# A change to a kernel

A Trainium2 kernel in Tile. Each change is traced through the code before it is run; then its result is given, and at the end why.

## The inputs

From the reference program:

~~~python
D_MODEL = 1024
BATCH = 1
SEQ = 1024
DEPTH = 1
D_MIX = D_MODEL
ATTN_HEADS = 4
QK_NOPE_DIM = 128
QK_ROPE_DIM = 64
QK_HEAD_DIM = QK_NOPE_DIM + QK_ROPE_DIM
V_HEAD_DIM = 128
ATTN_WIDTH = ATTN_HEADS * V_HEAD_DIM
Q_LORA_RANK = 256
KV_LORA_RANK = 128
ROPE_THETA = 10000.0
Q_BLOCK = 128
LRU_WIDTH = D_MIX - ATTN_WIDTH
LRU_HEADS = 4
LRU_BLOCK = LRU_WIDTH // LRU_HEADS
CONV_WIDTH = 4
LRU_C = 8.0
IN_SPLITS = [Q_LORA_RANK,
             Q_LORA_RANK + KV_LORA_RANK,
             Q_LORA_RANK + KV_LORA_RANK + QK_ROPE_DIM,
             Q_LORA_RANK + KV_LORA_RANK + QK_ROPE_DIM + LRU_WIDTH]
IN_PROJ_WIDTH = Q_LORA_RANK + KV_LORA_RANK + QK_ROPE_DIM + 2 * LRU_WIDTH
N_GROUPS = 4
EXPERTS_PER_GROUP = 8
N_EXPERTS = N_GROUPS * EXPERTS_PER_GROUP
TOP_K = 2
D_FF_EXPERT = 256
MOE_BLOCK = 128
EPS = 1e-6
kernel_name = 'hymba_mla_rglru_hmoe_adaln_layer'
~~~

The reference program's inputs, by name, type and shape:

~~~text
x: float32 [1, 1024, 1024]
c: float32 [1, 1024]
positions: int32 [1, 1024]
w_ada: float32 [1, 1024, 6144]
b_ada: float32 [1, 6144]
norm1_g: float32 [1, 1024]
w_in: float32 [1, 1024, 1472]
q_a_norm: float32 [1, 256]
w_q_b: float32 [1, 256, 768]
kv_a_norm: float32 [1, 128]
w_kv_b: float32 [1, 128, 1024]
q_norm: float32 [1, 192]
k_norm: float32 [1, 192]
conv_w: float32 [1, 4, 512]
conv_b: float32 [1, 512]
lru_wa: float32 [1, 4, 128, 128]
lru_ba: float32 [1, 512]
lru_wx: float32 [1, 4, 128, 128]
lru_bx: float32 [1, 512]
lru_lambda: float32 [1, 512]
attn_out_norm: float32 [1, 512]
lru_out_norm: float32 [1, 512]
w_out: float32 [1, 1024, 1024]
norm2_g: float32 [1, 1024]
w_router_group: float32 [1, 1024, 4]
b_router_group: float32 [1, 4]
w_router_expert: float32 [1, 1024, 32]
b_router_expert: float32 [1, 32]
w_gate: float32 [1, 32, 1024, 256]
w_up: float32 [1, 32, 1024, 256]
w_down: float32 [1, 32, 256, 1024]
~~~

## The kernel

This version passes the check below. Parts that the changes do not touch are left out, as marked.

~~~python
import numpy as np
from contextlib import ExitStack
import concourse.bass as bass
import concourse.tile as tile
from concourse import mybir
from concourse._compat import with_exitstack
from concourse.masks import make_identity
F32 = mybir.dt.float32
F32R = mybir.dt.float32r
BF = mybir.dt.bfloat16
I32 = mybir.dt.int32
U32 = mybir.dt.uint32
AF = mybir.ActivationFunctionType
OP = mybir.AluOpType
AX = mybir.AxisListType
PSUM = bass.MemoryType.PSUM
DRAM = bass.MemoryType.DRAM
D = 1024
S = 1024
NT = 8
# ... lines 21 to 27 stand in the diff
TWO_PI = 6.283185307179586
COLS = [("c", 8), ("n1g", 8), ("qa", 2), ("kva", 1), ("cw", 16), ("cb", 4), ("ba", 4), ("bx", 4),
        ("lam", 4), ("gq", 1), ("gk", 1), ("ao", 4), ("lo", 4), ("bada", 16), ("n2g", 8)]
COFF = {}
_o = 0
for _n, _w in COLS:
    COFF[_n] = (_o, _w)
    _o += _w
# ... lines 36 to 50 left out
GRP = [list(range(16 + 4 * g, 20 + 4 * g)) for g in range(4)]
UNITS = [(0, 0), (1, 0), (2, 0), (2, 1), (2, 2), GRP[0], (3, 0), (3, 1), (3, 2), GRP[1], (4, 0), (4, 1), (5, 0), (6, 0),
# ... lines 53 to 56 left out
def drain(g):
    for _ in g:
        pass
def merge(*gs):
    live = [[iter(g), n, 0] for g, n in gs]
    while live:
        m = min(live, key=lambda r: (r[2] + 1) / r[1])
        try:
            next(m[0])
            m[2] += 1
        except StopIteration:
            live.remove(m)
@with_exitstack
def layer(ctx, tc, A, out, dbg=None, stop=None):
    nc = tc.nc
# ... lines 72 to 77 stand in the diff
    ps = ctx.enter_context(tc.tile_pool(name="ps", bufs=1, space=PSUM))
    dram = ctx.enter_context(tc.tile_pool(name="dram", bufs=1, space=DRAM))
    def blk(name, dt=F32):
# ... lines 81 to 88 stand in the diff
    def dump(name, ap):
        if dbg is not None and name in dbg:
            SY.dma_start(dbg[name], ap)
    def rsq(o, ss, mul, eps, shape):
        x = smc.tile(shape, F32, name="rs_x")
        V.tensor_scalar(x, ss, mul, eps, op0=OP.mult, op1=OP.add)
        yield
        i = smc.tile(shape, I32, name="rs_i")
        V.tensor_scalar(i, x.bitcast(I32), 1, None, op0=OP.logical_shift_right)
        yield
        y = smc.tile(shape, F32, name="rs_y")
        V.tensor_scalar(y.bitcast(I32), i, -1, 0x5F3759DF, op0=OP.mult, op1=OP.add)
        yield
        t = smc.tile(shape, F32, name="rs_t")
        for it in range(3):
            V.tensor_mul(t, y, y)
            yield
            V.scalar_tensor_tensor(t, t, -0.5, x, op0=OP.mult, op1=OP.mult)
            yield
            V.scalar_tensor_tensor(o if it == 2 else y, t, 1.5, y, op0=OP.add, op1=OP.mult)
            yield
    def split(src, hi, lo, scale=None):
        if scale is None:
            SC.activation(hi, src, AF.Copy)
            V.tensor_sub(lo, src, hi)
        else:
            SC.activation(hi, src, AF.Copy, scale=scale)
            V.scalar_tensor_tensor(lo, src, scale, hi, op0=OP.mult, op1=OP.subtract)
    def mm3(o, lhi, llo, rhi, rlo, first, last):
        T.matmul(o, lhi, rhi, start=first, stop=False)
        T.matmul(o, lhi, rlo, start=False, stop=False)
        T.matmul(o, llo, rhi, start=False, stop=last)
    def t3(ap, t):
        return ap.rearrange("p (t f) -> p t f", t=t)
    col = const.tile([128, NCOL], F32, name="col")
    SY.dma_start(col, A["cols"])
    xs = []
    for t in range(NT):
        xt = blk("xt")
        SY.dma_start(xt, A["x"][t * 128:(t + 1) * 128, :])
        xs.append(xt)
    wada = []
    for k in range(8):
        for j in range(2):
            w = blk("wada")
            SY.dma_start(w, A["w_ada"][k * 128:(k + 1) * 128, j * 1024:(j + 1) * 1024])
            wada.append(w)
    row = const.tile([128, NROW], F32, name="row")
    SC.dma_start(row, bass.AP(tensor=A["rows"].tensor, offset=A["rows"].offset, ap=[[0, 128], [1, NROW]]))
    pos_i = const.tile([128, NT], I32, name="pos_i")
    SC.dma_start(pos_i, A["pos_c"])
# ... lines 140 to 154 left out
    V.tensor_scalar(tokm, tokc[:, :NT], -float(S), None, op0=OP.add)
# ... lines 156 to 159 left out
    ones_c = ones_f[:, 0:1]
# ... lines 161 to 163 left out
    V.tensor_scalar(mask, dif, 0.0, NEG, op0=OP.is_gt, op1=OP.mult)
# ... lines 165 to 177 left out
    sq = blk("sq")
    for hf in range(2):
        for j in range(4):
            SC.activation(sq, xs[hf * 4 + j], AF.Square, accum_out=ss8[:, hf * 4 + j:hf * 4 + j + 1])
        hs = slice(hf * 4, hf * 4 + 4)
        drain(rsq(iv8[:, hs], ss8[:, hs], 1.0 / D, EPS, [128, 4]))
# ... lines 184 to 186 left out
        for k in range(8):
            pt = bank("pt")
            for j in range(4):
                T.transpose(pt[:, j * 128:(j + 1) * 128], xs[hf * 4 + j][:, k * 128:(k + 1) * 128], ident)
            SC.activation(xT[k][:, hf * 512:hf * 512 + 512], pt, AF.Copy)
# ... lines 192 to 196 left out
    V.tensor_tensor(ang, posf[:, :, None].to_broadcast([128, NT, 32]),
                    RW("freq")[:, None, :].to_broadcast([128, NT, 32]), op=OP.mult)
    MAG = 12582912.0
    V.tensor_scalar(kk, ang, 1.0 / TWO_PI, MAG, op0=OP.mult, op1=OP.add)
    V.tensor_scalar(kk, kk, -MAG, None, op0=OP.add)
    V.tensor_scalar(kh, kk, MAG * 4096.0, None, op0=OP.add)
    V.tensor_scalar(kh, kh, -MAG * 4096.0, None, op0=OP.add)
    V.tensor_sub(kk, kk, kh)
# ... lines 205 to 214 stand in the diff
    V.tensor_scalar(ang, ang, PI, -PI, op0=OP.min, op1=OP.max)
    SC.activation(sin, ang, AF.Sin)
    V.scalar_tensor_tensor(ang, ang, -1.0, ang, op0=OP.mult, op1=OP.max)
    V.tensor_scalar(ang, ang, -1.0, TWO_PI / 4, op0=OP.mult, op1=OP.add)
# ... lines 219 to 225 stand in the diff
            g1 = RW(gn)[:, hf * 32:hf * 32 + 32][:, None, :].to_broadcast([128, NT, 32])
            V.tensor_mul(a[:, :, hf * 32:hf * 32 + 32], cos, g1)
            g2 = RW(gn)[:, 32 - hf * 32:64 - hf * 32][:, None, :].to_broadcast([128, NT, 32])
            V.scalar_tensor_tensor(b[:, :, hf * 32:hf * 32 + 32], sin, 1.0 if hf else -1.0, g2,
                                   op0=OP.mult, op1=OP.mult)
        tabs[nm] = (a, b)
    sp4 = const.tile([128, 4], F32, name="sp4")
    lx, le, ld, l2, lp = (const.tile([128, 4], F32, name=n) for n in ("lx", "le", "ld", "l2", "lp"))
    V.scalar_tensor_tensor(lx, C("lam"), -1.0, C("lam"), op0=OP.mult, op1=OP.max)
    SC.activation(le, lx, AF.Exp, scale=-1.0)
    V.tensor_scalar(ld, le, 2.0, None, op0=OP.add)
# ... lines 237 to 245 left out
    V.scalar_tensor_tensor(lp, lp, 2.0, lx, op0=OP.mult, op1=OP.add)
    V.tensor_scalar(sp4, lp, 4.0, None, op0=OP.mult)
    wraw, wsp, gws = {}, {}, {}
    def load_in(i):
        if i >= len(FT):
            return
        kind, j = FT[i]
        M = 64 if kind == "kr" else 128
        f0 = FCOL[kind] + j * 128
        w = blk("win")
        v = t3(w, 8)[:, :, :M]
# ... lines 257 to 269 stand in the diff
        M = 64 if FT[i][0] == "kr" else 128
        wh, wl = (t3(blk(n, F32R), 8)[:, :, :M] for n in ("winh", "winl"))
        split(wraw[i], wh, wl)
        wsp[i] = (wh, wl)
    load_in(0)
    load_in(1)
    rst = blk("rst")
    rsti = rb[0].bitcast(I32)
    SY.dma_start(rsti, bass.AP(tensor=A["pos_r"].tensor, offset=A["pos_r"].offset, ap=[[0, 128], [1, S]]))
    V.tensor_scalar(rst, rsti, 0, None, op0=OP.is_equal)
    split_in(0)
    pm = bank("pm")
    for k in range(8):
        for i in range(4):
            T.matmul(pm[32 * i:32 * i + 32, :], cs32[:, k, :], wada[2 * k + i // 2][:, (i % 2) * 512:(i % 2) * 512 + 512],
                     start=(k == 0), stop=(k == 7), skip_group_check=True)
    mrow0 = half("mrow0")
    SC.activation(mrow0, pm, AF.Copy)
    pm2 = bank("pm2")
    for c in range(4):
        T.matmul(pm2[:, c:16:4], mrow0[:, c * 128:(c + 1) * 128], ident[:, 0:128:32], start=True, stop=True)
    modc = const.tile([128, 16], F32, name="modc")
    V.tensor_add(modc, pm2[:, :16], C("bada"))
# ... lines 293 to 296 left out
    for k in range(8):
        SC.activation(xT[k], xT[k], AF.Identity, scale=sc1[:, k:k + 1], bias=sh1[:, k:k + 1])
        hi, lo = blk("hTh", F32R), blk("hTl", F32R)
        (V if k % 2 == 0 else G).tensor_copy(hi, xT[k])
        V.tensor_sub(lo, xT[k], hi)
        hTh.append(hi)
        hTl.append(lo)
# ... lines 304 to 309 left out
    def ada():
        for g in (1, 2):
            pm = bank("pm")
            for k in range(8):
                ws = []
                for i in range(4):
                    w = half("wad")
                    SY.dma_start(w, A["w_ada"][k * 128:(k + 1) * 128, g * 2048 + i * 512:g * 2048 + (i + 1) * 512])
                    ws.append(w)
                for i in range(4):
                    T.matmul(pm[32 * i:32 * i + 32, :], cs32[:, k, :], ws[i], start=(k == 0), stop=(k == 7),
                             skip_group_check=True)
                yield
            bt = half("adab")
            for i in range(4):
                b = A["b_ada"]
                SY.dma_start(bt[32 * i:32 * i + 32, :],
                             bass.AP(tensor=b.tensor, offset=b.offset + g * 2048 + i * 512, ap=[[0, 32], [1, 512]]))
            V.tensor_add(bt, bt, pm)
            pmc = bank("pmc")
            for c in range(4):
                T.matmul(pmc[:, c:16:4], bt[:, c * 128:(c + 1) * 128], ident[:, 0:128:32], start=True, stop=True)
            V.tensor_copy(mc[g], pmc[:, :16])
            for i in range(4):
                G.dma_start(mod_d[g * 2048 + i * 512:g * 2048 + (i + 1) * 512], bt[32 * i:32 * i + 1, :])
    lru = [None] * 4
    sqL = blk("sqL")
    latq, sqq = [], []
# ... lines 338 to 344 stand in the diff
        V.tensor_mul(dst, src, a[:, t0:t0 + n])
        V.tensor_mul(tmp[:, :, 0:32], src[:, :, 32:64], b[:, t0:t0 + n, 0:32])
        V.tensor_mul(tmp[:, :, 32:64], src[:, :, 0:32], b[:, t0:t0 + n, 32:64])
        V.tensor_add(dst, dst, tmp)
    def project(i):
        M = 64 if FT[i][0] == "kr" else 128
        wh, wl = wsp.pop(i)
        pp = [bank("pp"), bank("pp1")]
        for k in range(8):
            for n in range(2):
                nsl = slice(n * 512, n * 512 + 512)
                mm3(pp[n][:M], wh[:, k], wl[:, k], hTh[k][:, nsl], hTl[k][:, nsl], k == 0, k == 7)
            if k % 2:
                yield
        hold[i] = pp
    NS = [slice(0, 512), slice(512, 1024)]
    def conv(i):
        j = FT[i][1]
        pp = hold.pop(i)
        xr, xc = blk("xr"), blk("xc")
        for n in range(2):
            SC.activation(xr[:, NS[n]], pp[n], AF.Copy)
        for n in range(2):
            SC.activation(xc[:, NS[n]], pp[n], AF.Identity, scale=C("cw", j * 4 + 3), bias=C("cb", j))
# ... lines 369 to 371 left out
        hi, lo = blk("xch", F32R), blk("xcl", F32R)
        split(xc, hi, lo)
        xcs.append(xc)
        xch.append(hi)
        xcl.append(lo)
    def gate(j):
        gs = {}
        for nm in ("wa", "wx"):
            hi, lo = gws.pop((j, nm))
            gt = blk("gt_" + nm)
            for n in range(2):
                pg = bank("pg")
                mm3(pg, hi, lo, xch[j][:, NS[n]], xcl[j][:, NS[n]], True, True)
                SC.activation(gt[:, NS[n]], pg, AF.Sigmoid, bias=C("ba" if nm == "wa" else "bx", j))
            gs[nm] = gt
        tau, ii = gs["wa"], gs["wx"]
        SC.activation(tau, tau, AF.Tanh, scale=sp4[:, j:j + 1])
        V.tensor_max(tau, tau, rst)
        q = blk("lq")
        V.tensor_scalar(q, tau, 1.0, None, op0=OP.add)
# ... lines 392 to 394 left out
        V.scalar_tensor_tensor(tau, tau, 2.0, q, op0=OP.mult, op1=OP.mult)
# ... lines 396 to 399 left out
    def lat_q(i):
        j = FT[i][1]
        pp = hold.pop(i)
        lt, sq = blk("latq"), blk("sqq")
        for n in range(2):
            SC.activation(lt[:, NS[n]], pp[n], AF.Copy, scale=C("qa", j))
            SC.activation(sq[:, NS[n]], pp[n], AF.Square)
        latq.append(lt)
        sqq.append(sq)
    def lat_q_norm():
        pc = bank("pc")
        for t in range(NT):
            for a in range(2):
                T.matmul(pc[:, t:t + 1], sqq[a][:, t * 128:(t + 1) * 128], ones_c, start=(a == 0), stop=(a == 1))
        drain(rsq(r_q, pc[:, :NT], 1.0 / 256, EPS, [128, NT]))
    latk = []
    def lat_k(i):
        pp = hold[i]
        sq = blk("sqk")
        for n in range(2):
            SC.activation(sq[:, NS[n]], pp[n], AF.Square)
        hold["sqk"] = sq
    def lat_k_norm(i):
        pp = hold.pop(i)
        sq = hold.pop("sqk")
        iv = blk("ivk")
        lkh, lkl = blk("latkh", F32R), blk("latkl", F32R)
        for n in range(2):
            pb = bank("pb")
            T.matmul(pb, ones_f, sq[:, NS[n]], start=True, stop=True)
            V.tensor_scalar(iv[:, NS[n]], pb, 1.0 / 128, EPS, op0=OP.mult, op1=OP.add)
        SC.activation(iv, iv, AF.Sqrt)
        V.reciprocal(iv, iv)
        for n in range(2):
            V.scalar_tensor_tensor(sq[:, NS[n]], pp[n], C("kva", 0), iv[:, NS[n]], op0=OP.mult, op1=OP.mult)
        split(sq, lkh, lkl)
        latk.extend([lkh, lkl])
    def k_rope(i):
        pp = hold.pop(i)
        kr = blk("krT")
        for n in range(2):
            SC.activation(kr[:64, NS[n]], pp[n][:64], AF.Copy)
        hold["kr"] = kr
    def k_rope_post():
        kr = hold.pop("kr")
        pk = bank("pk")
        for t in range(NT):
            T.transpose(pk[:, t * 64:(t + 1) * 64], kr[:64, t * 128:(t + 1) * 128], ident[:64, :64])
        kb = blk("kb")
        sqr, tmp = t3(kb[:, :512], NT), t3(kb[:, 512:], NT)
        SC.activation(sqr, t3(pk, NT), AF.Square)
        V.tensor_reduce(ssr, sqr, op=OP.add, axis=AX.X)
        rope(krr, t3(pk, NT), NT, "k", 0, tmp)
    def gelu(i):
        j = FT[i][1]
        pp = hold.pop(i)
        ge = blk("gelu")
        for n in range(2):
            SC.activation(ge[:, NS[n]], pp[n], AF.Gelu_apprx_tanh)
        V.tensor_mul(lru[j], lru[j], ge)
        if j == 0:
            SC.activation(sqL, lru[j], AF.Square)
        else:
            SC.activation(ge, lru[j], AF.Square)
            G.tensor_add(sqL, sqL, ge)
# ... lines 465 to 469 left out
    for i in range(8):
# ... lines 471 to 474 left out
        for s, _ in enumerate(project(i)):
# ... lines 476 to 494 left out
        if i == 3:
            wk = blk("wk")
            SY.dma_start(wk, A["w_kv_b"])
            SY.dma_start(wq, A["w_q_b"].rearrange("(k p) f -> p k f", p=128))
        if i == 5:
            wkh, wkl = blk("wkh", F32R), blk("wkl", F32R)
            split(wk, wkh, wkl)
    drain(ag)
    SCALE = 192.0 ** -0.5
    attn = [None] * 4
    sqA = None
    def prep(h, P):
# ... lines 507 to 509 left out
        P.update(kTh=kTh, kTl=kTl, ks=ks, vh=vh, vl=vl)
        lkh, lkl = latk
        for t0 in range(0, NT, 2):
            pkk = t3(bank("pkv"), 2)
# ... lines 514 to 518 left out
            SC.activation(t3(kraw[:, tv], 2), pkk[:, :, :128], AF.Copy)
            split(pkk[:, :, 128:], t3(vh[:, tv], 2), t3(vl[:, tv], 2))
            yield
        sq = blk("sqh")
        SC.activation(sq, kraw, AF.Square)
        ssk = sm.tile([128, NT], F32, name="ssk")
        V.tensor_reduce(ssk, t3(sq, NT), op=OP.add, axis=AX.X)
# ... lines 526 to 529 left out
        yield from rsq(ik, ssk, 1.0 / 192, EPS, [128, NT])
        k3 = t3(kraw, NT)
        G.tensor_mul(k3, k3, ik[:, :, None].to_broadcast([128, NT, 128]))
        kp3 = t3(sq, NT)
        for r in range(2):
            G.tensor_mul(kp3[:, :, r * 64:r * 64 + 64], krr, ik[:, :, None].to_broadcast([128, NT, 64]))
# ... lines 536 to 539 left out
        def q_mm(t0):
            pq = t3(bank("pq"), 2)[:, :, :192]
            for a in range(2):
                for k in range(2):
                    T.matmul(pq[:, a], latq[k][:, (t0 + a) * 128:(t0 + a) * 128 + 128], wq[:, k, h * 192:(h + 1) * 192],
                             start=(k == 0), stop=(k == 1))
            qn = sm.tile([128, 2, 128], F32, name="qn", bufs=2)
            SC.activation(qn, pq[:, :, :128], AF.Copy)
            sqh = sm.tile([128, 2, 192], F32, name="sqh2", bufs=1)
            SC.activation(sqh, pq, AF.Square)
            qp = sm.tile([128, 2, 128], F32, name="qp", bufs=2)
            tm = sm.tile([128, 2, 64], F32, name="qtmp", bufs=1)
            rope(qp[:, :, :64], pq[:, :, 128:], 2, "q", t0, tm)
# ... lines 553 to 555 left out
        def q_t(t0):
            qn, qp = qst.pop(t0)
            if t0 % 4 == 0:
                Q.update({n: half(n, F32R) for n in ("qTh", "qTl", "qs", "ql")})
                for n in Q:
                    P[n, t0 // 4] = Q[n]
            pt = bank("ptq")
            for a in range(2):
                T.transpose(pt[:, a * 128:(a + 1) * 128], qn[:, a], ident)
            for a in range(2):
                T.transpose(pt[:, 256 + a * 128:256 + (a + 1) * 128], qp[:, a], ident)
            tv = slice((t0 % 4) * 128, (t0 % 4) * 128 + 256)
            split(pt[:, :256], Q["qTh"][:, tv], Q["qTl"][:, tv])
            SC.activation(Q["qs"][:, tv], pt[:, 256:], AF.Copy)
            V.tensor_sub(Q["ql"][:64, tv], pt[:64, 256:], Q["qs"][:64, tv])
        def k_t(c0):
            tv = slice(c0 * 128, c0 * 128 + 512)
            pt = bank("ptk")
            for a in range(4):
                T.transpose(pt[:, a * 128:(a + 1) * 128], k3[:, c0 + a], ident)
            split(pt, kTh[:, tv], kTl[:, tv], scale=gg)
            yield
            pt = bank("ptk2")
            for a in range(4):
                T.transpose(pt[:, a * 128:(a + 1) * 128], kp3[:, c0 + a], ident)
            SC.activation(ks[:, tv], pt, AF.Copy)
            V.tensor_sub(ks[64:, tv], pt[64:], ks[64:, tv])
# ... lines 583 to 599 left out
        yield from rsq(sq_, r2, 1.0 / 192, EPS, [128, NT])
        V.scalar_tensor_tensor(sq_, sq_, SCALE, r_q, op0=OP.mult, op1=OP.mult)
# ... lines 602 to 604 left out
        P.update(scq=sq_, nscq=nsq)
    NPREP = 4 + 2 + 12 + 1 + 8 + 4 + 2 + 12 + 1
    def scores(P, i):
        hf, c = i // 4, (i % 4) * 128
        qsl = slice(c, c + 128)
        qTh, qTl, qs, ql = (P[n, hf][:, qsl] for n in ("qTh", "qTl", "qs", "ql"))
# ... lines 611 to 616 left out
        Pt = blk("P")
        mx = sm.tile([128, 2], F32, name="mx")
        pss = []
        for ci, (o, w) in enumerate(ch):
            p = bank("pS")[:, :w]
            ksl = slice(o, o + w)
            T.matmul(p, qTh, P["kTh"][:, ksl], start=True, stop=False)
            T.matmul(p, qTh, P["kTl"][:, ksl], start=False, stop=False)
            T.matmul(p, qTl, P["kTh"][:, ksl], start=False, stop=False)
            T.matmul(p, qs, P["ks"][:, ksl], start=False, stop=False)
            lastc = ci == len(ch) - 1
            T.matmul(p, ql[:64], P["ks"][:64, ksl], start=False, stop=not lastc)
# ... lines 629 to 636 left out
        V.tensor_scalar(nb, mx[:, 0:1], m1, P["nscq"][:, i:i + 1], op0=OP.max, op1=OP.mult)
        l = sm.tile([128, 2], F32, name="l")
        for ci, (o, w) in enumerate(ch):
            SC.activation(Pt[:, o:o + w], pss[ci], AF.Exp, scale=P["scq"][:, i:i + 1], bias=nb,
                          accum_out=l[:, ci:ci + 1])
        hold["P", i] = (Pt, l, len(ch))
        yield
    def probs(i, PT):
        Pt, l, nch = hold.pop(("P", i))
# ... lines 646 to 655 left out
        for c0 in range(0, i + 1, 4):
            n = min(4, i + 1 - c0)
            pt = t3(bank("ptP"), 4)
            for a in range(n):
                T.transpose(pt[:, a], Pt[:, (c0 + a) * 128:(c0 + a + 1) * 128], ident)
            split(pt[:, :n], PT[c0 // 4][0][:, :n, qh:qh + 128], PT[c0 // 4][1][:, :n, qh:qh + 128])
# ... lines 662 to 671 left out
    def values(h, P, g, PT):
        nj = 2 * (g + 1)
        po = bank("po")[:, :256]
        for j in range(nj):
            js = slice(j * 128, j * 128 + 128)
            mm3(po, P["vh"][:, js], P["vl"][:, js], PT[j // 4][0][:, j % 4], PT[j // 4][1][:, j % 4], j == 0, j == nj - 1)
            if j % 4 == 3:
                yield
        gs = slice(g * 256, g * 256 + 256)
        SC.activation(attn[g][:, h * 256:h * 256 + 256], po, AF.Copy)
        if h == 0:
            SC.activation(sqA[:, gs], po, AF.Square)
        else:
            sq = sm.tile([128, 256], F32, name="sqa", bufs=2)
# ... lines 686 to 692 stand in the diff
        PT = {}
        for i in range(NT + 3):
            if i < NT:
                yield from scores(P, i)
            if 2 <= i < NT + 2:
                if i % 2 == 0:
                    PT[(i - 2) // 2] = new_pt((i - 2) // 2)
# ... lines 700 to 705 stand in the diff
            split_in(i + 1)
            yield from project(i)
            if i == 8:
                k_rope_post()
            gelu(i)
            yield
    P = {}
    gl = gl_steps()
    for _ in range(6):
        next(gl)
    merge((gl, 14), (prep(0, P), NPREP))
# ... lines 717 to 720 left out
    if stop == "prep":
        for n in ("qTh", "qTl", "qs", "ql"):
            for hf in range(2):
                ap = P[n, hf].bitcast(F32)
                if dbg is not None:
                    SY.dma_start(dbg[n][:, NS[hf]], ap[:64] if n == "ql" else ap)
        for n in ["kTh", "kTl", "ks", "vh", "vl", "scq"]:
            dump(n, P[n] if n == "scq" else P[n].bitcast(F32))
        return
    sqA = blk("sqA")
    woh, wol = [None] * 8, [None] * 8
    mrow = {}
    def mod_row(nm, i):
        mrow[nm] = blk("m_" + nm)
        SY.dma_start(mrow[nm], bass.AP(tensor=mod_d.tensor, offset=mod_d.offset + i * 1024, ap=[[0, 128], [1, 1024]]))
    mod_row("g1", 2)
    mA, mL = [None] * 4, [None] * 4
    def out_w(fs):
        raws = []
        for f in fs:
            w = blk("wo")
            SY.dma_start(w, A["w_out"][f * 128:(f + 1) * 128, :])
            raws.append(w)
        for f, w in zip(fs, raws):
            woh[f], wol[f] = blk("woh", F32R), blk("wol", F32R)
            G.tensor_mul(w, w, mrow["g1"])
            split(w, woh[f], wol[f], scale=C("ao", f) if f < 4 else C("lo", f - 4))
            yield
    def out_l():
        for g in range(4):
            mL[g] = blk("mLh", F32R), blk("mLl", F32R)
        for j in range(4):
            for g in range(4):
# ... lines 754 to 764 stand in the diff
    for h in range(H):
        Pn = {}
# ... lines 767 to 773 stand in the diff
            for g in range(4):
                if dbg is not None:
# ... lines 776 to 782 stand in the diff
    G2 = blk("G2")
    SY.dma_start(G2, bass.AP(tensor=A["norm2_g"].tensor, offset=A["norm2_g"].offset, ap=[[0, 128], [1, 1024]]))
    V.scalar_tensor_tensor(G2, mrow["sc2"], 1.0, G2, op0=OP.add, op1=OP.mult)
    h2_d = dram.tile([S, D], F32, name="h2_d")
    NXE = 2
    xe = [blk("xe") for _ in range(NXE)]
    for t in xe:
        G.memset(t, 0.0)
    SY.dma_start(out[S:S + 128, :], xe[0])
    wr = t3(half("wr")[:, :288], 8)
    SY.dma_start(wr, A["w_r"])
    wrg = c2.tile([128, 8, 36], F32, name="wrg")
    gc = c2.tile([128, 8], F32, name="gc")
    V.scalar_tensor_tensor(gc, mc[2][:, 0:8], 1.0, C("n2g"), op0=OP.add, op1=OP.mult)
    V.tensor_mul(wrg, wr, gc[:, :, None].to_broadcast([128, 8, 36]))
    shb = t3(blk("shb"), 8)
    V.tensor_copy(shb, mc[1][:, 8:16, None].to_broadcast([128, 8, 128]))
    pbr = bank("pbr")
    for k in range(8):
# ... lines 802 to 814 stand in the diff
    macc = c2.tile([128, 32], BF, name="macc")
    V.memset(macc, 0.0)
    lpad = c2.tile([128, 2, 8], F32, name="lpad")
    V.memset(lpad, -3.0e38)
    rec = c2.tile([128, NT, 2, 2], F32, name="rec")
    ptab = bank("ptab")[:, :64]
    St = [dict() for _ in range(NT)]
# ... lines 822 to 828 stand in the diff
            if f0 == 0:
                yield
            for f in range(4):
                c = slice(f * 256 + (t % 2) * 128, f * 256 + (t % 2) * 128 + 128)
                mm3(p, mh[:, c], ml[:, c], woh[f0 + f][:, NS[n]], wol[f0 + f][:, NS[n]], f == 0, f == 3)
# ... lines 834 to 848 stand in the diff
        for i, (c, a) in enumerate(((3.0, -0.5), (3.0, -0.5), (3.0, -0.5))):
            V.scalar_tensor_tensor(w[3], w[2], w[0], w[2], op0=OP.mult, op1=OP.mult)
            V.tensor_scalar(w[3], w[3], -0.5, 1.5, op0=OP.mult, op1=OP.add)
            V.tensor_mul(w[2] if i < 2 else w[4], w[3], w[2])
        St[t]["iv"] = w[4]
    def h2_rows(t):
        x1 = St[t]["x"]
        tsl = slice(t * 128, t * 128 + 128)
        G.dma_start(out[tsl, :], x1)
        h2 = sm.tile([128, D], F32, name="h2", bufs=2)
        V.scalar_tensor_tensor(h2, x1, St[t]["iv"], G2, op0=OP.mult, op1=OP.mult)
        G.tensor_add(h2, h2, mrow["sh2"])
        SY.dma_start(h2_d[tsl, :], h2)
    def x1_t(t):
        x1 = St[t]["x"]
        xT = [half("x1T") for _ in range(2)]
        for a in range(2):
            pt = bank("pth")
            for b in range(4):
                k = a * 4 + b
                T.transpose(pt[:, b * 128:(b + 1) * 128], x1[:, k * 128:(k + 1) * 128], ident)
            SC.activation(xT[a], pt, AF.Copy)
        St[t]["x1T"] = xT
    def router(t):
        xT = St[t].pop("x1T")
        pr = bank("pr")
        for k in range(8):
            T.matmul(pr[:, :36], xT[k // 4][:, (k % 4) * 128:(k % 4) * 128 + 128], wrg[:, k], start=(k == 0), stop=(k == 7))
        St[t]["pr"] = pr
    def route(t):
        pr = St[t].pop("pr")
        L = sm.tile([128, 36], F32, name="L", bufs=2)
        V.scalar_tensor_tensor(L, pr[:, :36], St[t]["iv"], brow, op0=OP.mult, op1=OP.add)
# ... lines 882 to 894 left out
        SC.activation(ge, L[:, :4], AF.Exp, bias=ng, accum_out=gp)
# ... lines 896 to 899 left out
        oh = sm.tile([128, 4], F32, name="oh")
        V.tensor_scalar(oh, iota[:, :4], gf, None, op0=OP.is_equal)
        yield
        sel = sm.tile([128, 4, 8], F32, name="sel", bufs=2)
        V.tensor_mul(sel, L[:, 4:].rearrange("p (g e) -> p g e", g=4), oh[:, :, None].to_broadcast([128, 4, 8]))
# ... lines 905 to 920 left out
        V.scalar_tensor_tensor(ef, gf.to_broadcast([128, 2]), 8.0, ef, op0=OP.mult, op1=OP.add)
# ... lines 922 to 928 left out
        V.tensor_scalar(w1, d, 1.0, None, op0=OP.add)
# ... lines 930 to 935 left out
        St[t]["mb"] = mb
        St[t]["ef"] = ef
        yield
    def places(t):
        mb, ef = St[t].pop("mb"), St[t].pop("ef")
        pp = bank("ppos")
        T.matmul(pp[:, :32], tri, mb, start=True, stop=False)
        T.matmul(pp[:, :32], ones_b, macc, start=False, stop=True)
        V.tensor_add(macc, macc, mb)
        scr = sm.tile([128, 32], F32, name="scr", bufs=2)
        for c, Mx in ((0, M1), (1, M2)):
            V.scalar_tensor_tensor(scr, pp[:, :32], 1.0, Mx[:, t], op0=OP.mult, op1=OP.mult,
                                   accum_out=slot[:, t, c:c + 1])
        V.scalar_tensor_tensor(rec[:, t, :, 0], slot[:, t], -1.0, tokm[:, t:t + 1].to_broadcast([128, 2]),
                               op0=OP.mult, op1=OP.add)
        for c, Mx in ((0, M1), (1, M2)):
            oh = sm.tile([128, 128], F32, name="ohs", bufs=2)
            V.tensor_scalar(oh, iota, slot[:, t, c:c + 1], None, op0=OP.is_equal)
# ... lines 954 to 956 left out
            T.matmul(ptab, oh, rh.rearrange("p c e -> p (c e)"), start=(t == 0 and c == 0), stop=(t == NT - 1 and c == 1))
    W = {}
    def load(rows):
        ws = []
        for b in range(6):
            w = blk("ew")
            SY.dma_start(w, A["w_e"][rows, b * 1024:(b + 1) * 1024])
            ws.append(w)
        return ws
    def load_p(p):
        if p < 2:
            W[p] = load(slice(p * 128, p * 128 + 128))
        else:
            permi = hold["permi"]
# ... lines 971 to 991 stand in the diff
    tk0 = c2.tile([128, 2], I32, name="tk0")
    V.tensor_scalar(tk0, ptab[:, 0:2], trash, None, op0=OP.add)
    tb = c2.tile([128, 64], F32, name="tb")
    V.tensor_copy(tb, ptab)
    nx = [0]
    def gather(idx):
        x = xe[nx[0] % NXE]
# ... lines 999 to 1003 left out
    pcn = bank("pcn")
    T.matmul(pcn[:, :32], ones_b, macc, start=True, stop=True)
    keyr = c2.tile([128, 32], F32, name="keyr")
    V.scalar_tensor_tensor(keyr, pcn[:, :32], 32.0, keyc, op0=OP.mult, op1=OP.add)
    scr = c2.tile([32, 32], F32, name="scr32")
    kcol = c2.tile([32, 1], F32, name="kcol")
    V.scalar_tensor_tensor(scr, keyr[:32], 1.0, ident[:32, :32], op0=OP.mult, op1=OP.mult, accum_out=kcol)
    rank = c2.tile([32, 1], F32, name="rank")
    V.scalar_tensor_tensor(scr, keyr[:32], kcol, ones_f[:32, :32], op0=OP.is_gt, op1=OP.mult, accum_out=rank)
    R = c2.tile([32, 32], F32, name="R")
    V.tensor_scalar(R, iota[:32, :32], rank, None, op0=OP.is_equal)
    pP = bank("pP")
    T.matmul(pP[0:1, :32], tokc[:32, 0:1], R, start=True, stop=True)
    permi = c2.tile([1, 32], I32, name="permi")
    hold["permi"] = permi
    V.tensor_copy(permi, pP[0:1, :32])
    pT = bank("pT")
    for c in range(2):
        T.transpose(pT[:32, c * 128:c * 128 + 128], tb[:, c * 32:c * 32 + 32], ident)
    tT = c2.tile([32, 256], F32, name="tT")
    V.tensor_copy(tT, pT[:32, :256])
    pS_ = bank("psort")
# ... lines 1026 to 1031 left out
    smi = c2.tile([128, 4], I32, name="smi")
    smw = c2.tile([128, 4], F32, name="smw")
    for j in range(4):
        V.tensor_copy(smi[32 * j:32 * j + 32], tki[:32, 16 + j:32:4])
        V.tensor_copy(smw[32 * j:32 * j + 32], tkw[:32, 16 + j:32:4])
    tow = c2.tile([128, NOV], F32, name="tow")
    toi = c2.tile([128, NOV], I32, name="toi")
    nit = c2.tile([1, 1], I32, name="nit")
# ... lines 1040 to 1046 stand in the diff
        V.tensor_reduce(rk, big_, op=OP.add, axis=AX.X)
        def steps(r, start, at, shape, name):
            o = c2.tile(shape, F32, name=name)
            V.tensor_scalar(o, r, float(at[0][0]) - 0.5, float(at[0][1]), op0=OP.is_gt, op1=OP.mult)
            for p, d in at[1:]:
                q = sm.tile(shape, F32, name="st_" + name, bufs=1)
                V.tensor_scalar(q, r, float(p) - 0.5, float(d), op0=OP.is_gt, op1=OP.mult)
                V.tensor_add(o, o, q)
            if start:
                V.tensor_scalar(o, o, float(start), None, op0=OP.add)
# ... lines 1057 to 1061 left out
        V.scalar_tensor_tensor(full, full, -1.0, pcn[:, :32], op0=OP.mult, op1=OP.add)
        ci = c2.tile([128, 32], I32, name="ci")
        V.tensor_scalar(ci, full, 0.0, 127.0, op0=OP.max, op1=OP.add)
        V.tensor_scalar(ci, ci, 7, None, op0=OP.logical_shift_right)
# ... lines 1066 to 1070 left out
        V.scalar_tensor_tensor(exb, inc, float(NST), nov, op0=OP.add, op1=OP.subtract)
        V.tensor_copy(nit, inc[0:1, 31:32])
        V.tensor_tensor(big_, inc[:, None, :].to_broadcast([128, 32, 32]), iota[:, :32, None].to_broadcast([128, 32, 32]),
                        op=OP.is_le)
        itf = c2.tile([128, 32], F32, name="itf")
        V.tensor_reduce(itf, big_, op=OP.add, axis=AX.X)
        V.tensor_copy(item, itf[0:1, :])
        mt = t3(half("mt")[:, :256], NT)
        look = []
        for nm, r in (("rkt", rk), ("ext", exb)):
            o = c2.tile([128, NT, 2], F32, name=nm)
# ... lines 1082 to 1097 left out
        V.tensor_scalar(off, off, 0.0, None, op0=OP.max)
        V.tensor_copy(si, off)
        V.tensor_scalar(si, si, 7, None, op0=OP.logical_shift_right)
# ... lines 1101 to 1104 left out
        ge = c2.tile(SH, F32, name="ge_")
        V.tensor_tensor(ge, m, stat, op=OP.is_ge)
        V.tensor_sub(ext, ext, stat)
        V.tensor_sub(ext, ext, sba)
        V.tensor_mul(ext, ext, ge)
        V.tensor_add(ext, ext, sba)
        V.tensor_add(ext, ext, m)
        V.tensor_add(ext, ext, neg)
# ... lines 1113 to 1119 stand in the diff
            bo = t3(ob[:, 640:640 + NT * NOV], NT)
            V.tensor_tensor(bo, iota[:, None, :NOV].to_broadcast([128, NT, NOV]),
                            ext[:, :, c:c + 1].to_broadcast([128, NT, NOV]), op=OP.is_equal)
            rh = ob[:, :NT * 2 * NOV].rearrange("p (t a e) -> p t a e", t=NT, a=2)
            V.tensor_tensor(rh, bo[:, :, None, :].to_broadcast([128, NT, 2, NOV]),
                            rec[:, :, c, :, None].to_broadcast([128, NT, 2, NOV]), op=OP.mult)
            for t in range(NT):
                T.matmul(pto, oh[:, t], rh[:, t].rearrange("p a e -> p (a e)"), start=(t == 0 and c == 0),
                         stop=(t == NT - 1 and c == 1))
        V.tensor_scalar(toi, pto[:, :NOV], trash, None, op0=OP.add)
        V.tensor_copy(tow, pto[:, NOV:])
    def xpose(x):
        xT = [half("xeT") for _ in range(2)]
        for a in range(2):
            pt = bank("pxe")
            for b in range(4):
                k = a * 4 + b
                T.transpose(pt[:, b * 128:(b + 1) * 128], x[:, k * 128:(k + 1) * 128], ident)
            if a == 0:
                SC.activation(xT[a], pt, AF.Copy)
            else:
                V.tensor_copy(xT[a], pt)
        return xT
    def act(pg, wcol):
        sg = half("sg")[:, :256]
        SC.activation(sg, pg[:, :256], AF.Silu)
        hid = half("hid")[:, :256]
        V.scalar_tensor_tensor(hid, sg, wcol, pg[:, 256:], op0=OP.mult, op1=OP.mult)
        return hid
    def hid_t(hid):
        pt = bank("pht")
        for a in range(2):
            T.transpose(pt[:, a * 128:(a + 1) * 128], hid[:, a * 128:(a + 1) * 128], ident)
        hT = half("hT")[:, :256]
        SC.activation(hT, pt[:, :256], AF.Copy)
        return hT
    def parts(ws):
        n = 128 // len(ws)
        return [(w, slice(j * n, j * n + n)) for j, w in enumerate(ws)]
    def gate_up(ws, xT, mid=None):
        pg = bank("pgu")
        for k in range(8):
            if k == 4 and mid:
                mid()
            for w, r in parts(ws):
                c = (k % 4) * 128
                T.matmul(pg[r], xT[k // 4][:, c + r.start:c + r.stop], w[k // 2][:, NS[k % 2]], start=(k == 0), stop=(k == 7),
                         skip_group_check=True)
        return pg
    def down(ws, hT, scat):
        y = sm.tile([128, D], F32, name="y", bufs=2)
        py = [bank("py"), bank("py1")]
        for a in range(2):
            for n in range(2):
                for w, r in parts(ws):
                    T.matmul(py[n][r], hT[:, a * 128 + r.start:a * 128 + r.stop], w[4 + a][:, NS[n]], start=(a == 0),
                             stop=(a == 1), skip_group_check=True)
        for n in range(2):
            V.tensor_mul(y[:, NS[n]], py[n], mrow["g2"][:, NS[n]])
# ... lines 1179 to 1183 left out
            g = u[0] // 4 - 4
            return smi[:, g:g + 1], smw[:, g:g + 1], [(32 * j, tki[:32, u[j]:u[j] + 1]) for j in range(4)]
        p, m = u
        if m:
            i = toi[:, SBASE[p] + m - 1:SBASE[p] + m]
            return i, tow[:, SBASE[p] + m - 1:SBASE[p] + m], [(0, i)]
        i = tki[:CAP[p], p:p + 1]
        return i, tkw[:, p:p + 1], [(0, i)]
# ... lines 1192 to 1198 stand in the diff
            if nl < len(ORDER):
                load_p(ORDER[nl])
                nl += 1
        if n + 2 < len(UNITS):
            xrow[n + 2] = gather(plan(UNITS[n + 2])[0])
        ws = [W[p] for p in u] if len(u) == 4 else [W[u[0]]]
        _, wcol, scat = plan(u)
        pg = gate_up(ws, X.pop(n), lambda: n + 1 < len(UNITS) and X.update({n + 1: xpose(xrow.pop(n + 1))}))
# ... lines 1207 to 1212 stand in the diff
            ixc = sm.tile([128, 1], I32, name="ixc", bufs=1)
            wc = sm.tile([128, 1], F32, name="wc", bufs=1)
            ec = sm.tile([1, 1], I32, name="ec", bufs=1)
            V.tensor_copy(ixc, toi[:, bass.ds(it + NST, 1)])
            V.tensor_copy(wc, tow[:, bass.ds(it + NST, 1)])
            V.tensor_copy(ec, item[0:1, bass.ds(it, 1)])
            r = nc.values_load(ec[0:1, 0:1], engines=[mybir.EngineType.SP], min_val=0, max_val=31,
                               skip_runtime_bounds_check_because="an expert")
# ... lines 1221 to 1224 left out
def lay_out(inputs):
    a = {k: np.asarray(v) for k, v in inputs.items()}
    f = {k: v[0] for k, v in a.items() if k not in ("c",)}
    colv = lambda v, n: np.ascontiguousarray(v.reshape(n, 128).T)
    cw = f["conv_w"].reshape(4, 4, 128).transpose(2, 1, 0).reshape(128, 16)
    parts = {
# ... lines 1231 to 1233 left out
        "gk": colv(f["k_norm"][:128], 1), "ao": colv(f["attn_out_norm"], 4), "lo": colv(f["lru_out_norm"], 4),
        "bada": colv(f["b_ada"][:2048], 16), "n2g": colv(f["norm2_g"], 8),
    }
    cols = np.ascontiguousarray(np.concatenate([parts[n] for n, _ in COLS], axis=1))
    inv = (np.float32(1.0) / np.float32(10000.0) ** (np.arange(0, 64, 2, dtype=np.float32) / np.float32(64.0)))
    rows = np.concatenate([f["q_norm"][128:], f["k_norm"][128:], inv.astype(np.float32),
                           f["b_router_group"], f["b_router_expert"]])
    we = np.concatenate([
        np.concatenate([f["w_gate"].reshape(NE, 8, 128, FF), f["w_up"].reshape(NE, 8, 128, FF)], axis=3)
        .transpose(0, 2, 1, 3).reshape(NE, 128, 4096),
        f["w_down"].reshape(NE, 2, 128, D).transpose(0, 2, 1, 3).reshape(NE, 128, 2048)], axis=2).reshape(NE * 128, 6144)
    wr = np.concatenate([f["w_router_group"], f["w_router_expert"]], axis=1)
# ... lines 1246 to 1251 left out
def kernel(**inputs):
# ... lines 1253 to 1256 left out
    for name, a in lay_out(inputs).items():
        a = np.ascontiguousarray(a)
        arrays["in_" + name] = a
        args[name] = nc.dram_tensor("in_" + name, a.shape, mybir.dt.from_np(a.dtype), kind="ExternalInput").ap()
    o = nc.dram_tensor("out_0", (S + 128, D), F32, kind="ExternalOutput").ap()
# ... lines 1262 to 1264 left out
    return r.results[0]["out_0"][:S].reshape(1, S, D)
~~~

## The check

Each version is built for the chip and then run in the instruction-level simulator with its race detector on. The run must end, and the outputs must be finite and agree with the reference within bounds. A version can fail by a data race, a semaphore race, a deadlock, NaN or inf, wrong values, a read of memory that it has not written, or a refusal by the build. The simulator fills memory that was never written with NaN and refuses most reads of bytes that still belong to an earlier tile. Tile gives a tile its slot at its first write; tiles of one tag take their slots in the order in which the code first writes them, while other ready work may be reordered; a deadlock over slots is found when the kernel is built.

## Change 1, to the kernel above

~~~diff
--- before.py
+++ after.py
@@ -21,7 +21,8 @@
 H = 4
 NE = 32
 FF = 256
-NBLK = 37
+NBLK = 36
+NX = 2
 NHALF = 12
 EPS = 1e-6
 NEG = -1.0e30
@@ -72,6 +73,7 @@
     V, SC, G, T, SY = nc.vector, nc.scalar, nc.gpsimd, nc.tensor, nc.sync
     const = ctx.enter_context(tc.tile_pool(name="const", bufs=1))
     big = ctx.enter_context(tc.tile_pool(name="big", bufs=1))
+    c2 = ctx.enter_context(tc.tile_pool(name="c2", bufs=1))
     smc = ctx.enter_context(tc.tile_pool(name="smc", bufs=4))
     stage = ctx.enter_context(ExitStack())
     sm = stage.enter_context(tc.tile_pool(name="sm1", bufs=4))
@@ -81,8 +83,10 @@
         return big.tile([128, 1024], dt, name=name, tag="b", bufs=NBLK)
     def half(name, dt=F32):
         return big.tile([128, 512], dt, name=name, tag="h", bufs=NHALF)
-    TAGS = {'pp': 'p', 'pS': 'p', 'pL': 'p', 'py': 'p', 'py1': 'p', 'ptab': 'p', 'pm': 'p', 'pm2': 'p', 'pmc': 'p', 'pt': 'q', 'pg': 'q', 'pb': 'q', 'pc': 'q', 'pk': 'q', 'ptP': 'q', 'po': 'q', 'pth': 'q', 'pr': 'q', 'ppos': 'q', 'pbr': 'q', 'pc2': 'q', 'pcn': 'q', 'pP': 'q', 'pT': 'q', 'psort': 'q', 'pto': 'q', 'pxe': 'q', 'pht': 'q', 'pp1': 'r', 'pkv': 'r', 'pq': 'r', 'ptq': 'r', 'ptk': 'r', 'ptk2': 'r', 'pA': 'r', 'pgu': 'r'}
+    TAGS = {'pp': 'p', 'pS': 'p', 'pL': 'p', 'py': 'p', 'py1': 'p', 'ptab': 'p', 'pm': 'p', 'pm2': 'p', 'pmc': 'p', 'pt': 'q', 'pg': 'q', 'pb': 'q', 'pc': 'q', 'pk': 'q', 'ptP': 'q', 'po': 'q', 'pth': 'q', 'pr': 'q', 'ppos': 'q', 'pbr': 'q', 'pc2': 'q', 'pcn': 'q', 'pP': 'q', 'pT': 'q', 'psort': 'q', 'pto': 'p', 'pxe': 'q', 'pht': 'q', 'pp1': 'r', 'pkv': 'r', 'pq': 'r', 'ptq': 'r', 'ptk': 'r', 'ptk2': 'r', 'pA': 'r', 'pgu': 'r'}
     TBUF = {'p': 3, 'q': 3, 'r': 2}
+    def xtile(name):
+        return big.tile([128, 1024], F32, name=name, tag="x", bufs=NX)
     def bank(name):
         tg = TAGS.get(name, "p")
         return ps.tile([128, 512], F32, name=name, tag=tg, bufs=TBUF[tg])
@@ -205,10 +209,10 @@
     def trunc(v, bits):
         m, e = np.frexp(v)
         return float(np.ldexp(np.floor(m * 2.0 ** bits) / 2.0 ** bits, e))
-    c1 = trunc(TWO_PI, 12)
-    c2 = trunc(TWO_PI - c1, 12)
-    c3 = float(np.float32(TWO_PI - c1 - c2))
-    for cc in (c1, c2, c3):
+    p1 = trunc(TWO_PI, 12)
+    p2 = trunc(TWO_PI - p1, 12)
+    p3 = float(np.float32(TWO_PI - p1 - p2))
+    for cc in (p1, p2, p3):
         V.scalar_tensor_tensor(ang, kh, -cc, ang, op0=OP.mult, op1=OP.add)
         V.scalar_tensor_tensor(ang, kk, -cc, ang, op0=OP.mult, op1=OP.add)
     PI = 3.1415925
@@ -219,7 +223,7 @@
     SC.activation(cos, ang, AF.Sin)
     tabs = {}
     for nm, gn in (("q", "gqp"), ("k", "gkp")):
-        tb_ = sm.tile([128, 1024], F32, name="tab_" + nm, bufs=1) if nm == "q" else blk("tab_" + nm)
+        tb_ = xtile("tab_" + nm)
         a = t3(tb_[:, :512], NT)
         b = t3(tb_[:, 512:], NT)
         for hf in range(2):
@@ -257,13 +261,13 @@
         SY.dma_start(v, A["w_in"][:, f0:f0 + M].rearrange("(k p) f -> p k f", p=128))
         wraw[i] = v
     def load_gate(j):
-        for nm in ("wa", "wx"):
-            g = sm.tile([128, 128], F32, name="gw", bufs=2)
-            SY.dma_start(g, A["lru_" + nm][j])
-            hi = sm.tile([128, 128], F32R, name="gwh", bufs=4)
-            lo = sm.tile([128, 128], F32R, name="gwl", bufs=4)
-            split(g, hi, lo)
-            gws[j, nm] = (hi, lo)
+        g = half("gw")
+        for c, nm in enumerate(("wa", "wx")):
+            SY.dma_start(g[:, c * 128:c * 128 + 128], A["lru_" + nm][j])
+        hl = half("gws", F32R)
+        split(g[:, :256], hl[:, :256], hl[:, 256:])
+        for c, nm in enumerate(("wa", "wx")):
+            gws[j, nm] = hl[:, c * 128:c * 128 + 128], hl[:, 256 + c * 128:384 + c * 128]
     def split_in(i):
         if i >= len(FT):
             return
@@ -338,7 +342,7 @@
     xch, xcl, xcs = [], [], []
     r_q = const.tile([128, NT], F32, name="r_q")
     ssr = const.tile([128, NT], F32, name="ssr")
-    krr = t3(sm.tile([128, 512], F32, name="krr", bufs=1), NT)
+    krr = t3(half("krr"), NT)
     hold = {}
     def rope(dst, src, n, nm, t0, tmp):
         a, b = tabs[nm]
@@ -686,7 +690,7 @@
             SC.activation(sq, po, AF.Square)
             G.tensor_add(sqA[:, gs], sqA[:, gs], sq)
         yield
-    def attention(h, P):
+    def attention(h, P, done=None):
         if h == 0:
             for g in range(4):
                 attn[g] = blk("attn")
@@ -700,6 +704,8 @@
                 yield from probs(i - 2, PT[(i - 2) // 2])
             if i >= 4 and i % 2 == 0:
                 yield from values(h, P, (i - 4) // 2, PT.pop((i - 4) // 2))
+                if done:
+                    done((i - 4) // 2)
     def gl_steps():
         for i in range(8, 12):
             load_in(i + 2)
@@ -754,11 +760,19 @@
                 gs = slice(g * 256, g * 256 + 256)
                 split(lru[j][:, gs], mL[g][0][:, j * 256:j * 256 + 256], mL[g][1][:, j * 256:j * 256 + 256])
                 yield
-    def out_a():
-        for g in range(4):
-            mA[g] = blk("mAh", F32R), blk("mAl", F32R)
-            split(attn[g], mA[g][0], mA[g][1])
-            yield
+    ivL = c2.tile([128, NT], F32, name="ivL")
+    ivA = c2.tile([128, NT], F32, name="ivA")
+    ss2 = c2.tile([128, NT, 2], F32, name="ss2")
+    def norms(iv, sq, ts):
+        n = len(ts)
+        pc = bank("pc2")
+        for t in ts:
+            T.matmul(pc[:, t:t + 1], sq[:, t * 128:(t + 1) * 128], ones_c, start=True, stop=True)
+        drain(rsq(iv[:, ts[0]:ts[0] + n], pc[:, ts[0]:ts[0] + n], 1.0 / 512, EPS, [128, n]))
+    def out_a(g):
+        mA[g] = blk("mAh", F32R), blk("mAl", F32R)
+        split(attn[g], mA[g][0], mA[g][1])
+        norms(ivA, sqA, [2 * g, 2 * g + 1])
     def chain(*gs):
         for g in gs:
             yield from g
@@ -767,7 +781,8 @@
         if h + 1 < H:
             merge((attention(h, P), 50), (prep(h + 1, Pn), NPREP))
         else:
-            merge((attention(h, P), 50), (chain(out_w([4, 5, 6, 7]), out_l()), 22))
+            norms(ivL, sqL, list(range(NT)))
+            merge((attention(h, P, out_a), 50), (chain(out_w([4, 5, 6, 7]), out_l()), 22))
         P = Pn
     if stop == "attn":
         for h in range(H):
@@ -776,7 +791,6 @@
                     SY.dma_start(dbg[f"attn{h}"][:, g * 256:g * 256 + 256], attn[g][:, h * 256:h * 256 + 256])
         return
     stage.close()
-    c2 = ctx.enter_context(tc.tile_pool(name="c2", bufs=1))
     sm = stage.enter_context(tc.tile_pool(name="sm2", bufs=2))
     for nm, i in (("sh2", 3), ("sc2", 4), ("g2", 5)):
         mod_row(nm, i)
@@ -802,13 +816,7 @@
         T.matmul(pbr[:, :36], shb[:, k], wr[:, k], start=(k == 0), stop=(k == 7))
     brow = c2.tile([128, 36], F32, name="brow")
     V.tensor_add(brow, pbr[:, :36], RW("br"))
-    drain(chain(out_w([0, 1, 2, 3]), out_a()))
-    pc = bank("pc2")
-    for t in range(NT):
-        T.matmul(pc[:, t:t + 1], sqA[:, t * 128:(t + 1) * 128], ones_c, start=True, stop=True)
-        T.matmul(pc[:, NT + t:NT + t + 1], sqL[:, t * 128:(t + 1) * 128], ones_c, start=True, stop=True)
-    iv2 = c2.tile([128, 2 * NT], F32, name="iv2")
-    drain(rsq(iv2, pc[:, :2 * NT], 1.0 / 512, EPS, [128, 2 * NT]))
+    drain(out_w([0, 1, 2, 3]))
     slot = c2.tile([128, NT, 2], F32, name="slot")
     M1 = c2.tile([128, NT, 32], F32, name="M1")
     M2 = c2.tile([128, NT, 32], F32, name="M2")
@@ -822,7 +830,7 @@
     def w_mm(t, n):
         tsl = slice(t * 128, t * 128 + 128)
         if n == 0:
-            St[t]["x"] = sm.tile([128, D], F32, name="xr2", bufs=2)
+            St[t]["x"] = xtile("xr2")
             SY.dma_start(St[t]["x"], A["x"][tsl, :])
         pL, pA = bank("pL"), bank("pA")
         for (mh, ml), p, f0 in ((mL[t // 2], pL, 4), (mA[t // 2], pA, 0)):
@@ -834,15 +842,12 @@
         yield
         x = St[t]["x"]
         xn = x[:, NS[n]]
-        V.scalar_tensor_tensor(xn, pL, iv2[:, NT + t:NT + t + 1], xn, op0=OP.mult, op1=OP.add)
-        V.scalar_tensor_tensor(xn, pA, iv2[:, t:t + 1], xn, op0=OP.mult, op1=OP.add)
-        if n == 0:
-            St[t]["ss"] = sm.tile([128, 2], F32, name="ss2", bufs=2)
-        SC.activation(half("sqx"), xn, AF.Square, accum_out=St[t]["ss"][:, n:n + 1])
+        V.scalar_tensor_tensor(xn, pL, ivL[:, t:t + 1], xn, op0=OP.mult, op1=OP.add)
+        V.scalar_tensor_tensor(xn, pA, ivA[:, t:t + 1], xn, op0=OP.mult, op1=OP.add)
+        SC.activation(half("sqx"), xn, AF.Square, accum_out=ss2[:, t, n:n + 1])
     def norm2(t):
-        ss = St[t].pop("ss")
         w = [sm.tile([128, 1], F32, name=f"nv{i}", bufs=2) for i in range(5)]
-        V.tensor_add(w[0], ss[:, 0:1], ss[:, 1:2])
+        V.tensor_add(w[0], ss2[:, t, 0:1], ss2[:, t, 1:2])
         V.tensor_scalar(w[0], w[0], 1.0 / D, EPS, op0=OP.mult, op1=OP.add)
         V.tensor_scalar(w[1].bitcast(I32), w[0].bitcast(I32), 1, None, op0=OP.logical_shift_right)
         V.tensor_scalar(w[2].bitcast(I32), w[1].bitcast(I32), -1, 0x5F3759DF, op0=OP.mult, op1=OP.add)
@@ -971,21 +976,27 @@
             r = nc.values_load(permi[0:1, p:p + 1], engines=[mybir.EngineType.SP], min_val=0, max_val=31,
                                skip_runtime_bounds_check_because="a permutation")
             W[p] = load(bass.ds(r * 128, 128))
-    def finish(t):
+    def head(t):
         x1_t(t)
         router(t)
         norm2(t)
+    def tail(t):
         drain(route(t))
         places(t)
-        h2_rows(t)
     for t in range(NT):
         drain(w_mm(t, 0))
+        if t >= 2:
+            tail(t - 2)
+        drain(w_mm(t, 1))
         if t >= 1:
-            finish(t - 1)
-        drain(w_mm(t, 1))
+            head(t - 1)
+            h2_rows(t - 1)
         if t in (4, 6):
             load_p(t // 2 - 2)
-    finish(NT - 1)
+    head(NT - 1)
+    tail(NT - 2)
+    h2_rows(NT - 1)
+    tail(NT - 1)
     stage.close()
     sm = stage.enter_context(tc.tile_pool(name="sm3", bufs=2))
     trash = tokc[:, NT:NT + 1]
@@ -1040,7 +1051,7 @@
     item = c2.tile([1, 32], I32, name="item")
     def overflow_tables():
         NN = [128, NT, 32]
-        big_ = t3(blk("ovs"), 32)
+        big_ = t3(sm.tile([128, 1024], F32, name="ov", bufs=2), 32)
         rk = c2.tile([128, 32], F32, name="rk")
         V.tensor_tensor(big_, keyr[:, None, :].to_broadcast([128, 32, 32]), keyr[:, :, None].to_broadcast([128, 32, 32]),
                         op=OP.is_gt)
@@ -1113,7 +1124,7 @@
         V.scalar_tensor_tensor(rec[:, :, :, 0], pf, -1.0, tokm[:, :, None].to_broadcast(SH), op0=OP.mult, op1=OP.add)
         pto = bank("pto")[:, :2 * NOV]
         for c in range(2):
-            oh = t3(blk("oho"), NT)
+            oh = t3(sm.tile([128, 1024], F32, name="ov", bufs=2), NT)
             V.tensor_tensor(oh, iota[:, None, :].to_broadcast([128, NT, 128]), pf[:, :, c:c + 1].to_broadcast([128, NT, 128]),
                             op=OP.is_equal)
             ob = blk("obo")
@@ -1192,7 +1203,6 @@
     for p in ORDER[2:LEAD]:
         load_p(p)
     nl = LEAD
-    overflow_tables()
     X = {0: xpose(xrow.pop(0))}
     for n, u in enumerate(UNITS):
         for _ in range(len(u) if len(u) == 4 else u[1] == 0):
@@ -1207,6 +1217,8 @@
         hid = act(pg, wcol)
         hT = hid_t(hid)
         down(ws, hT, scat)
+        if n == 1:
+            overflow_tables()
     nv = nc.values_load(nit[0:1, 0:1], min_val=0, max_val=31, skip_runtime_bounds_check_because="a sum of tokens")
     with tc.If(nv > 0):
         with tc.For_i(0, nv, 1) as it:
~~~

### Trace

1. Hunks in order.
- `NBLK = 36`, `NX = 2`: one block fewer in tag "b"; a new tag "x" with two slots.
- Pool `c2` opens beside `const`, before the stage pools.
- `pto` moves from PSUM tag 'q' to 'p'; `xtile` is added.
- Constants `c1, c2, c3` become `p1, p2, p3`.
- `tab_q` and `tab_k` go to tag "x".
- `load_gate`: one half "gw" and one half "gws" per j.
- `krr` goes to a half.
- `attention` gains `done`, called after each `values`.
- `norms` is new; `out_a(g)` runs per group; `ivL`, `ivA`, `ss2` live in `c2`.
- Head 3 runs `norms(ivL, ...)` and passes `out_a`.
- The old `pc2`/`iv2` code is dropped.
- `xr2` goes to tag "x".
- `finish` splits into `head`, `tail`, `h2_rows`.
- The `ov` tiles go to sm3.
- `overflow_tables()` moves from before the unit loop to the end of trip n == 1.

2. Rename hunk. Would the float `c2` have hidden the pool `c2`, now opened earlier? `for cc in (p1, p2, p3)` uses the new names, and no printed line rebinds `c2`. The pool survives.

3. Tag "x". Tiles in first-write order: tab_q, tab_k, xr2(0), xr2(1), ... tab_k is last read by `rope(krr, ...)`, tab_q by `rope(qp...)` in prep(3). xr2(0) and xr2(1) then take the slots. xr2(2) is written at `w_mm(2, 0)`; xr2(0) is last read in `h2_rows(0)`, at the end of trip 1. xr2(7) follows `h2_rows(5)` in trip 6. Two slots suffice, because every `tail` reads `St[t]["iv"]` and `pr`, not x.

4. Does `iv` survive to `tail`? `nv4` has two slots. norm2(0) runs in trip 1 and route(0) in trip 2, before head(1) in that trip. At the end head(7) writes nv4 for t = 7 while 6 is live; 5 was consumed by tail(5) in trip 7. `ss2` has a column per t, both halves written before `norm2(t)`. Both hold.

5. PSUM 'q', three slots. At the end pr(6) is held while head(7) writes pth, pth and pr(7). The two pth banks are released by `SC.activation(xT[a], pt, AF.Copy)`, so pr(7) obtains one; then route(6) frees pr(6) and ppos follows. `ptab` holds one 'p' slot and leaves two for pL. No cycle here.

6. `load_gate`: g has 256 columns used, and hl 512: hi in 0:256, lo in 256:512. For c = 1, hi is 128:256 and lo 384:512, which `gws[j, nm]` gives. Both columns of g are loaded by DMA before `split`. The indices agree.

7. `norms`: for `out_a(g)` ts = [2g, 2g+1]; sqA columns g*256 to g*256+255 are finished for h = 3 by `values`, after which `done` is called. Each matmul is its own start/stop group on its own column, so clearing written-bits in the bank loses no partial sum. For ivL, sqL is complete after the gelu steps. ivA and ivL are written before `w_mm` reads them.

8. Blocks in head 3. Around i = 6 a full count gives attn 3, mA 2, sqA, m_g1, five key/value blocks, woh/wol 8, mL 8: 28. P for 4, 5, 6 adds 3, PT[1] 2, PT[2] 4: 37 against 36. Does that deadlock? PT[1] is complete after probs(3), and `values(1)` writes only attn and sqA, needing no "b" slot. It can run ahead and release two blocks, since ready work may be reordered. At i = 8, values(2) can likewise free PT[2]. Tight, but the printed lines show no certain cycle.

9. Halves: krr takes one of 12 until its last read in prep(3). With 8 for P of head h and 4 for the next head, the last wait is on P[.., 0], released by scores(3), which writes no half. That wait ends.

10. Now `overflow_tables`. What does it write that the loop reads? `V.tensor_scalar(toi, pto[:, :NOV], trash, None, op0=OP.add)` and `V.tensor_copy(tow, pto[:, NOV:])`. The allocation is `toi = c2.tile([128, NOV], I32, name="toi")`; no other printed line writes toi, and the listing from there to the function definition holds no memset.

11. First trips. The printed start is `UNITS = [(0, 0), (1, 0), (2, 0), (2, 1), ...`.
n = 0: `gather(plan(UNITS[2])[0])`, unit (2, 0), m = 0, index from `tki[:CAP[p], p:p + 1]`. Written already.
n = 1: `n + 2` is 3, unit (2, 1), m = 1. `plan` takes `if m:` and returns `toi[:, SBASE[p] + m - 1:SBASE[p] + m]`. The gather is emitted here, above `gate_up` and `down` of trip 1. Only after `down(ws, hT, scat)` comes `if n == 1: overflow_tables()`.

12. Could the builder's tracking put the write first? Dependencies follow accesses in code order: the gather is a read with no earlier writer, and the table write that follows it is at best a write after that read. Reordering cannot turn it into a producer. The index column is read while toi has never been written, and since a tile receives its slot at the first write, the read even precedes the slot. The old order called `overflow_tables()` before the loop.

13. Could gather's hidden lines avoid reading its argument? Lines 999 to 1003 are left out, but `gather(idx)` is named for the rows it fetches and `idx` is its only parameter. For n = 2, unit (2, 2) comes after the call and is sound. So only the first overflow unit of expert rank 2 is affected, on every schedule.

14. Remaining places. `pcn` is held in 'q' from its matmul until the table code, through two trips; pxe and pht rotate through the other two slots. `pto` in 'p' competes with py and py1, which `down` releases after its multiplies. `nit` and `item` are read after the loop. Space: `c2` now coexists with sm1, against the removal of tab_q, krr and the gate tiles there; the total cannot be formed.

15. Weighing. The read of toi at n = 1 is certain on every schedule. A slot deadlock among the 36 blocks, or a space refusal from `c2` beside sm1, would be met earlier at build, but neither follows from the printed lines. The forecast is a read of the never-written index tile, reported as uninitialised memory or as an index out of bounds.

Verdict before the run: it reads memory that it has not written, or goes out of bounds (chance of passing: 4 in 100).

### Result

The version read memory that it had not written, or went out of bounds.

~~~text
RuntimeError: Attempt to read data for sbuf tensor toi_5664 (id: 1031) accessed memory that's uninitialized
~~~

## Trying a fix

Steps 11 and 12 found this fault: `toi_5664` (id 1031) is the `toi` index tile, read by trip 1's gather for unit (2, 1). The tables must precede that gather; the end of trip 0 supplies this and keeps them inside the loop.

~~~diff
--- before.py
+++ after.py
@@ -1218,5 +1218,5 @@
         hT = hid_t(hid)
         down(ws, hT, scat)
-        if n == 1:
+        if n == 0:
             overflow_tables()
     nv = nc.values_load(nit[0:1, 0:1], min_val=0, max_val=31, skip_runtime_bounds_check_because="a sum of tokens")
~~~

Trips before the loop and trip 0 gather only units 0 to 2, all with m = 0; unit 3 is the first reader of `toi`, and its gather now follows the write. The version was built, so its space total fitted. The two `obo` blocks now queue one trip earlier behind expert weights, and a slot cycle there is possible but unlikely, since trip 0 releases six blocks. Faults in later units or the dynamic loop may have been hidden. Chance of passing: 86 in 100.

The patched version passed the check.

The run confirms that the tables are ready in time and that the `obo` blocks cause no slot cycle; the patched version was not run on a chip. The patch cures the fault. It gives up one unit of delay: the tables follow one unit, not two. That units 0 and 1 are gathered before the loop rests on left-out lines. The other hunks passed together; no run tested one alone.

## Why change 1 failed

Tile's dependencies follow the order in which the code makes the accesses, so a write traced later cannot feed an earlier read. The lookahead line stood in the kernel before the change too, protected by the call before the loop.

A chip would be harmed: the gather would take leftover SBUF bytes as row indices, and fetch wrong rows or abort, depending on bounds handling that is not printed (not run).

The trace in hindsight. Steps 11 and 12 decided it, and both hold.

Step 8 is false in "`values(1)` writes only attn and sqA": for head 3 it also writes the bank `po` and the tile `sqa`. Neither has tag "b", so its conclusion stands. The count leaves out the `lru` tiles that `out_l` may still be splitting then, whose tag is not printed.

Step 9 is false in "the last wait is on P[.., 0]". `q_t` writes eight halves for each head, so for h = 0 and 1 `krr`, the eight of head h and the eight of the next head make 17 against 12. Five must be released, and `P[.., 0]` gives only four, so the last wait is on a tile of `P[.., 1]`, released by `scores(7)`. No printed line of `scores` writes a half, and the build met no slot cycle there.

Steps 9 and 13 leaned on left-out lines: the rest of prep, and the body of `gather`.

The failing version was built and ran as far as the read, so neither the 36 blocks nor `c2` beside sm1 stopped the build, which settles those doubts of step 15. The patched version keeps both.

To carry over. When a table-building call is moved into a loop that prefetches, find the first trip whose lookahead (here `n + 2`) reads the table, and check that the call is traced before that prefetch, not merely before the trip that uses the rows.
